# A change to a kernel

A Trainium2 kernel in raw Bass. Each change is traced through the code before it is run; then its result is given, and at the end why.

## The inputs

From the reference program:

~~~python
D_MODEL = 1024
BATCH = 1
SEQ = 256
DEPTH = 2
N_MIXERS = 2
N_A_LAYERS = (DEPTH + 1) // 2
N_B_LAYERS = DEPTH // 2
EPS = 1e-6
D_FF = ((8 * D_MODEL // 3 + 127) // 128) * 128
A_DK = 128
A_DV = 128
A_HEADS = D_MODEL // A_DK
A_CONV = 4
A_CHUNK = 64
B_HD = 64
B_HEADS = D_MODEL // B_HD
B_KV_HEADS = 4
B_WINDOW = 128
B_BLOCK = 128
DEPTH_2 = 1
HEAD_DIM = 64
ATTN_Q_HEADS = D_MODEL // (2 * HEAD_DIM)
ATTN_KV_HEADS = ATTN_Q_HEADS // 4
ATTN_GROUP = ATTN_Q_HEADS // ATTN_KV_HEADS
ATTN_WIDTH = ATTN_Q_HEADS * HEAD_DIM
KV_WIDTH = ATTN_KV_HEADS * HEAD_DIM
WINDOW = 128
BLOCK = 128
ROPE_THETA = 500000.0
ROT_DIM = HEAD_DIM // 4
RWKV_HEADS = D_MODEL // (2 * HEAD_DIM)
RWKV_WIDTH = RWKV_HEADS * HEAD_DIM
DECAY_RANK = 64
ICLR_RANK = 64
GATE_RANK = 128
N_BRANCH = 2
D_FF_2 = 4 * D_MODEL
PLE_DIM = 256
NORM_EPS = 1e-6
GN_EPS = 64e-5
O_Q = 0
O_K = O_Q + ATTN_WIDTH
O_V = O_K + KV_WIDTH
O_RWKV = O_V + KV_WIDTH
O_GATE = O_RWKV + RWKV_COLS
_drawn_inputs = setup_inputs
def setup_inputs(seed=0):
    out = dict(first_inputs(seed))
    for name, value in second_inputs(seed + 1).items():
        if name != "x":
            out[name + "_2"] = value
    return out
def setup_inputs(seed=0):
    import zlib
    import numpy as np
    out = dict(_drawn_inputs(seed))
    spreads = {}
    factors = {'ffn1_norm': 3.741,
     'ffn2_norm': 4.946,
     'a_out_norm': 4.998,
     'b_sinks': 8.577,
     'q_norm_2': 8.0,
     'k_norm_2': 8.0,
     'sink_2': 8.0,
     'w2_2': 4.435,
     'k_k_2': 4.038,
     'k_a_2': 3.266,
     'lnx_w_2': 3.857,
     'lnx_b_2': 8.0,
     'norm_ple_2': 26.328,
     'b_b_in': 6.519,
     'b_b_out': 6.877}
    for name, (base, spread) in spreads.items():
        noise = np.random.default_rng([zlib.crc32(name.encode()), seed]).standard_normal(out[name].shape)
        drawn = base * np.exp(spread * noise) if base else spread * noise
        out[name] = __import__('jax').numpy.asarray(drawn.astype(out[name].dtype))
    for name, factor in factors.items():
        out[name] = (out[name] * factor).astype(out[name].dtype)
    return out
~~~

## The kernel

This version passes the check below. Parts that the changes do not touch are left out, as marked.

~~~python
import numpy as np
import concourse.bass as bass
from concourse import mybir
F32 = mybir.dt.float32
F32R = mybir.dt.float32r
U32 = mybir.dt.uint32
ALU = mybir.AluOpType
ACT = mybir.ActivationFunctionType
AX = mybir.AxisListType
P = 128
T = 256
NB = T // P
D = 1024
KD = D // P
# ... lines 15 to 28 left out
CONST_PARTS = [
    ("ident", P), ("ones", P), ("ones_head", P), ("upto", P), ("rotate", P), ("cos", T), ("sin", T),
    ("strict_up", P), ("neg_low", P), ("band_prev", T), ("band_first", T), ("band_last", T), ("tiny", 4),
]
MASK_PARTS = [("mask_fwd", 4 * P), ("mask_bwd", 4 * P), ("merge", LEVELS * P), ("merge_t", LEVELS * P)]
def _places(parts):
    where, cols = {}, 0
    for name, n in parts:
        where[name] = (cols, cols + n)
        cols += n
    return where, cols
CONST_AT, CONST_COLS = _places(CONST_PARTS)
MASK_AT, MASK_COLS = _places(MASK_PARTS)
def constants():
# ... lines 43 to 45 left out
    c["ident"] = p == f
# ... lines 47 to 59 left out
        for half in (0, 8):
# ... lines 61 to 63 left out
    up, upi, lo, loi = p < f, p <= f, p > f, p >= f
    c["strict_up"] = up
    c["mask_fwd"] = np.concatenate([up, upi, up, upi], 1)
    c["mask_bwd"] = np.concatenate([up, loi, lo, loi], 1)
# ... lines 68 to 97 left out
N_ROWS_A, N_ROWS_B = _rows()
JOBS = [("gu0", "narrow", 11), ("down0", "wide", 11), ("a_in", "narrow", 8), ("a_out", "wide", 4),
        ("gu1", "narrow", 11), ("down1", "wide", 11), ("gu2", "narrow", 11), ("down2", "wide", 11),
        ("b_in", "narrow", 3), ("b_out", "wide", 4), ("gu3", "narrow", 11), ("down3", "wide", 11),
        ("in2", "narrow", 9), ("up_attn", "wide", 2), ("up_rwkv", "wide", 2), ("out2", "wide", 4),
        ("ff1", "narrow", 8), ("ff2", "wide", 16), ("ple", "wide", 1), ("ple_gate", "wide", 4)]
PIECE_OF, FILL_OF, COUNT_OF = {}, {}, {}
_p = _f = 0
for _name, _kind, _n in JOBS:
    PIECE_OF[_name], FILL_OF[_name], COUNT_OF[_name] = _p, _f, _n
# ... lines 108 to 114 stand in the diff
    def take(self, name, shape, dt=F32):
        n = 1
        for x in shape[1:]:
            n *= x
        n *= 1 if dt == mybir.dt.uint8 else 4
        t = self.nc.alloc_sbuf_tensor_at(name, list(shape), dt, offset=self.at)
        self.at += -(-n // 32) * 32
        assert self.at <= self.end, (name, self.at, self.end)
        return t
class Chain:
    def __init__(self, eng, sem):
        self.eng, self.sem, self.n, self.turn = eng, sem, 0, 0
# ... lines 127 to 130 left out
def repeat(eng, n, body, chain=None, links=0):
    if n == 0:
        return
    if n == 1:
        body(0)
        return
    start = chain.n if chain else 0
    with eng.Fori(0, n) as i:
        if chain:
            chain.turn = i * links
        body(i)
    if chain:
        assert chain.n - start == links, (chain.n - start, links)
        chain.turn, chain.n = 0, start + links * n
def build(nc, A, out, stop=None):
# ... lines 146 to 150 left out
    xT = fixed.take("xT", [P, KD, T])
    cst = fixed.take("cst", [P, CONST_COLS])
    msk = fixed.take("msk", [P, MASK_COLS], mybir.dt.uint8)
    cols = fixed.take("cols", [P, 2 * P])
    bcast = fixed.take("bcast", [P, 40])
    p_hi = fixed.take("p_hi", [P, 2, T], F32R)
    p_lo = fixed.take("p_lo", [P, 2, T], F32R)
# ... lines 158 to 162 left out
    full3 = fixed.take("full3", [P, 3, 2, T])
    h_at = fixed.at
    h_hi = fixed.take("h_hi", [P, KD, T], F32R)
    h_lo = fixed.take("h_lo", [P, KD, T], F32R)
    arena = fixed.at
    end = 229344
    m = Map(nc, arena, end)
    g_hi = m.take("g_hi", [P, NF, T], F32R)
# ... lines 171 to 181 stand in the diff
        a, b = CONST_AT[name]
        return cst[:, a:b]
    def mask8(name):
        a, b = MASK_AT[name]
        return msk[:, a:b]
    def column(name, i=0):
        if name in ROWS_A:
            return cols[:, ROWS_A[name][0] + i:ROWS_A[name][0] + i + 1]
        return cols[:, P + ROWS_B[name][0] + i:P + ROWS_B[name][0] + i + 1]
    ident = constant("ident")
# ... lines 192 to 195 left out
    D_ps = nc.alloc_psum_tensor("dense_ps", [P, 4, 512], F32)
    M_ps = nc.alloc_psum_tensor("mixer_ps", [P, 4, 512], F32)
    sems = {}
    def sem(name):
        if name not in sems:
            sems[name] = nc.alloc_semaphore(name)
        return sems[name]
    def alone(eng):
        eng.nop().then_inc(sem("passed"), 1)
# ... lines 205 to 207 left out
    piece_used = sem("piece_used")
    half_filled = sem("half_filled")
    dense_drained = sem("dense_drained")
    sq_ready = sem("sq_ready")
    sq_folded = sem("sq_folded")
    sq_summed = sem("sq_summed")
    gate_scaled = sem("gate_scaled")
    ss_ready = sem("ss_ready")
    rstd_ready = sem("rstd_ready")
# ... lines 217 to 223 stand in the diff
    gated = {"gu0": ("ffn1_w_gu", 0), "gu1": ("ffn2_w_gu", 0), "gu2": ("ffn1_w_gu", 1), "gu3": ("ffn2_w_gu", 1)}
    downs = {"down0": ("ffn1_w_down", 0), "down1": ("ffn2_w_down", 0), "down2": ("ffn1_w_down", 1),
             "down3": ("ffn2_w_down", 1)}
    others = {"a_in": "a_w_in", "a_out": "a_w_out", "b_in": "b_w_in", "b_out": "b_w_out", "in2": "w_in_2",
              "up_attn": "w_up_attn_2", "up_rwkv": "w_up_rwkv_2", "out2": "w_out_2", "ff1": "w_ff1_2",
              "ff2": "w_ff2_2", "ple": "w_ple_2", "ple_gate": "w_ple_gate_2"}
    STAGES = ["start", "ffn0", "mixer_a", "ffn1", "ffn2", "mixer_b", "ffn3", "final_norm", "hybrid",
              "ffn4", "ple", "finish"]
    if stop:
        STAGES = STAGES[:STAGES.index(stop) + 1] + ["finish"]
    jobs_of = {"ffn0": ["gu0", "down0"], "mixer_a": ["a_in", "a_out"], "ffn1": ["gu1", "down1"],
               "ffn2": ["gu2", "down2"], "mixer_b": ["b_in", "b_out"], "ffn3": ["gu3", "down3"],
               "hybrid": ["in2", "up_attn", "up_rwkv", "out2"], "ffn4": ["ff1", "ff2"],
# ... lines 237 to 239 left out
    pieces_of = {n: 2 * c if k == "narrow" else c for n, k, c in JOBS}
    n_pieces = PIECE_OF[jobs[-1]] + pieces_of[jobs[-1]] if jobs else 0
    NORM = {"ffn0": 0, "mixer_a": 1, "ffn1": 2, "ffn2": 3, "mixer_b": 4, "ffn3": 5, "final_norm": 6,
            "hybrid": 7, "ffn4": 8, "ple": 9}
    NORM_COL = {"ffn0": ("ffn1_norm", 0), "mixer_a": ("mix_norm", 0), "ffn1": ("ffn2_norm", 0),
# ... lines 245 to 247 left out
    BEFORE = {"mixer_a": "down0", "ffn1": "a_out", "ffn2": "down1", "mixer_b": "down2", "ffn3": "b_out",
# ... lines 249 to 251 left out
    for j in ("gu0", "gu1", "gu2", "gu3", "ff1"):
        chunk_of[j] = n_chunks
        n_chunks += COUNT_OF[j]
    LATE_SCALE = [s for s in STAGES if s in ("ffn0", "ffn1", "ffn2", "mixer_b", "ffn3", "hybrid", "ffn4")]
    stage_of = {j: s for s, js in jobs_of.items() for j in js}
    wide_jobs = [n for n, k, _ in JOBS if k == "wide"]
    x_ready = sem("x_ready")
    x_final = sem("x_final")
    def x_ready_at(stage):
        return 1 if stage == "ffn0" else 2
# ... lines 262 to 265 left out
    def wait_half(eng, job, e):
        if e == 0:
            eng.wait_ge(half_filled, wide_jobs.index(job) + 1)
        else:
            eng.wait_ge(piece_used, PIECE_OF[job] + pieces_of[job])
# ... lines 271 to 340 left out
    def inverse_pe(pe, nt_of, x, xt, y, ready, batch, last):
        for lv in range(LEVELS):
# ... lines 343 to 354 left out
            for half in range(2):
                pe.wait_ge(y_kept, 12 * batch + 2 * (lv - 1) + half + 1)
                pe.wait_ge(inv_up, 14 * batch + 2 * (lv - 1) + half + 1)
                for s_ in range(4 * half, 4 * half + 4):
# ... lines 359 to 361 left out
                    if lv < LEVELS - 1 or s_ % 4 in range(*last[1]):
                        end_ = pe.matmul(D_ps[:, half, o_], y[:, s_, :], xt[:, s_, :], start=True, stop=True)
# ... lines 364 to 369 left out
    def inverse_dve(dve, nt4_of, x, xt, batch, last):
        for lv in range(LEVELS):
            for half in range(2):
# ... lines 373 to 377 left out
                for i, (out_, name) in enumerate(((x, "merge"), (xt, "merge_t"))):
# ... lines 379 to 383 left out
                    else:
                        data = (banks(half, 1, D_ps) if i else banks(2 + half, 1))[:, a:b, :]
# ... lines 386 to 390 left out
    def mixer_a_pe(pe, run_narrow, wide):
# ... lines 392 to 399 left out
        for b in range(NB):
            last = pe.transpose(M_ps[:, 1, 16 * b:16 * b + 16], ba_fm[:, P * b:P * b + P], ident[0:16, 0:16])
# ... lines 402 to 405 left out
        pe.wait_ge(dense_drained, 2 + FILL_OF["a_in"] + COUNT_OF["a_in"])
        def group(g):
# ... lines 408 to 415 left out
            for h in range(HG):
                for b in range(NB):
                    pe.transpose(banks(0, 2)[:, 2 * h + b, :], kn[:, h, P * b:P * b + P], ident)
                    last = pe.transpose(banks(2, 2)[:, 2 * h + b, :], v_now[:, h, P * b:P * b + P], ident)
# ... lines 420 to 427 left out
            for h in range(HG):
                for b in range(NB):
                    kb = kn[:, h, P * b:P * b + P]
                    pe.matmul(banks(2, 2)[:, 2 * h + b, :], kb, kb, start=True, stop=True)
                    last = pe.matmul(banks(0, 2, D_ps)[:, 2 * h + b, :], kb, qn[:, h, P * b:P * b + P],
# ... lines 433 to 469 left out
    def mixer_a_act(act, link, narrow, splits):
        f0 = FILL_OF["a_in"]
        def conv(c, q):
# ... lines 473 to 477 left out
            for i in range(4):
                ps = D_ps[:, 2 * ((f0 + q) % 2) + i // 2, T * (i % 2):T * (i % 2) + T]
                w = cols[:, bass.ds(P + ROWS_B["a_w_conv"][0] + 72 + i + 4 * c, 1)]
# ... lines 481 to 535 left out
    def mixer_a_pool(pool):
        def group(g):
# ... lines 538 to 540 left out
            pool.tensor_copy(inv_t[:, :, :], over_mid(ident, 8)).then_inc(a_init, 1)
# ... lines 542 to 550 left out
    def mixer_a_dve(dve, link, narrow, splits, split_act):
# ... lines 552 to 554 left out
        split_act(ba_raw[:, :, :], ba_hi[:, :, 0:16], ba_lo[:, :, 0:16]).then_inc(ba_ready, 1)
        def conv(c, q):
# ... lines 557 to 565 left out
            last.then_inc(dense_drained, 1)
            dve.wait_ge(dense_drained, 2 + f0 + c + 1)
            dve.nop().then_inc(a_conv, 1)
        narrow("a_in", conv, 2, 0, 6)
        def z(c, q):
            dve.wait_ge(a_z, c + 1)
            zc = z_gate[:, 4 * c:4 * c + 4, :]
            dve.tensor_scalar(zc, zc, column("a_out_norm"), None, ALU.mult).then_inc(dense_drained, 1)
# ... lines 574 to 590 left out
        dve.nop().then_inc(a_gate[5], 1)
        dve.nop().then_inc(a_free, 1)
# ... lines 593 to 642 left out
        for half in range(2):
            k4 = slice(4 * half, 4 * half + 4)
            split_act(qkv[:, 16 + 4 * half:20 + 4 * half, :], o_hi[:, k4, :], o_lo[:, k4, :]).then_inc(a_osplit, 2)
# ... lines 646 to 699 left out
    def att_dve(dve, link, groups, small_, buf, sink, o_hi_, o_lo_, split_act, base):
# ... lines 701 to 716 left out
        for n, g in enumerate(groups):
# ... lines 718 to 728 left out
            split_act(o_, o_hi_[:, k2, t_], o_lo_[:, k2, t_]).then_inc(att_out, 1)
# ... lines 730 to 757 left out
    def mixer_b_dve(dve, link, narrow, splits, split_act, before_norm, by_rms):
        f0 = FILL_OF["b_in"]
        def body(c, q):
            ps = D_ps[:, 2 * ((f0 + q) % 2):2 * ((f0 + q) % 2) + 2, :].rearrange("p a (k t) -> p (a k) t", t=T)
            dve.tensor_tensor(qkv_b[:, 4 * c:4 * c + 4, :], ps, by_rms(4), ALU.mult).then_inc(dense_drained, 1)
            dve.wait_ge(dense_drained, 2 + f0 + c + 1)
            for i in range(4):
                last = dve.tensor_scalar(qkv_b[:, 4 * c + i, :], qkv_b[:, 4 * c + i, :], column("b_b_in", 4 * c + i),
                                         None, ALU.add)
            last.then_inc(b_qkv, 1)
        narrow("b_in", body)
        dve.wait_ge(att_vturned, 1)
        dve.tensor_copy(v_tok_b[:, :, :, :], D_ps[:, 3, :].rearrange("p (u b i) -> p u b i", u=2, b=2)).then_inc(att_vtok, 1)
# ... lines 771 to 774 left out
        for e in range(2):
# ... lines 776 to 780 left out
            last.then_inc(dense_drained, 1)
# ... lines 782 to 861 left out
    def load_lora(act):
        act.wait_ge(x_ready, 2)
        act.dma_start(lora[0:64, :, :], A["w2_2"][0].rearrange("d r c -> r d c")).then_inc(lora_loaded, 16)
        act.dma_start(lora[64:128, :, :], A["a2_2"][0].rearrange("d r c -> r d c")).then_inc(lora_loaded, 16)
        act.dma_start(g2w[:, :], A["g2_2"][0]).then_inc(lora_loaded, 16)
    def hybrid_pe(pe, run_narrow, wide):
        run_narrow("in2")
        pe.wait_ge(dense_drained, 2 + FILL_OF["in2"] + COUNT_OF["in2"])
# ... lines 870 to 987 left out
    def hybrid_pool(pool):
        pool.wait_ge(x_ready, 2)
# ... lines 990 to 992 left out
        pool.wait_ge(dense_drained, 2 + FILL_OF["in2"] + 5)
        pool.tensor_tensor(zs[:, :, :], zp[:, :, 0:T], zp[:, :, 2:T + 2], ALU.add).then_inc(c_sum, 1)
        pool.wait_ge(piece_used, PIECE_OF["in2"] + 2 * COUNT_OF["in2"])
        pool.memset(gram[:, :, :], 0.0).then_inc(c_edge, 1)
        def tile(i):
# ... lines 998 to 1000 left out
            pool.tensor_copy(xt_r[:, :, :], over_mid(ident, 8)).then_inc(r_init, 1)
        repeat(pool, 4, tile)
    def hybrid_act(act, link, narrow, splits):
# ... lines 1004 to 1007 left out
        def gates_(c, q):
            act.wait_ge(dense_drained, 2 + f0 + 5 + c + 1)
# ... lines 1010 to 1072 left out
    def hybrid_dve(dve, link, narrow, splits, split_act, by_rms):
        f0 = FILL_OF["in2"]
        def keep(c, q):
            ps = D_ps[:, 2 * ((f0 + q) % 2):2 * ((f0 + q) % 2) + 2, :].rearrange("p a (k t) -> p (a k) t", t=T)
            if c == 0:
                dve.tensor_tensor(qk[:, 0:4, :], ps, by_rms(4), ALU.mult).then_inc(dense_drained, 1)
            elif c == 1:
                dve.tensor_tensor(qk[:, 4, :], ps[:, 0, :], rstd[:, :], ALU.mult)
                dve.tensor_tensor(v_c[:, 0, :], ps[:, 1, :], rstd[:, :], ALU.mult)
                dve.tensor_tensor(zp[:, 0:2, 1:T + 1], ps[:, 2:4, :], by_rms(2), ALU.mult).then_inc(dense_drained, 1)
            else:
                dve.tensor_tensor(zp[:, 4 * c - 6:4 * c - 2, 1:T + 1], ps, by_rms(4),
                                  ALU.mult).then_inc(dense_drained, 1)
# ... lines 1086 to 1088 left out
        def gates_(c):
            ps = D_ps[:, 2 * ((f0 + 5 + c) % 2):2 * ((f0 + 5 + c) % 2) + 2, :].rearrange("p a (k t) -> p (a k) t", t=T)
            dve.tensor_tensor(gts[:, 4 * c:4 * c + 4, :], ps, by_rms(4), ALU.mult).then_inc(dense_drained, 1)
# ... lines 1092 to 1102 left out
        for c in range(4):
            narrow("in2", lambda _c, q: gates_(c), 0, 5 + c, 1)
# ... lines 1105 to 1111 left out
        for i, (a, b) in enumerate([(0, 2), (2, 4), (4, 5)]):
# ... lines 1113 to 1118 left out
        att_dve(dve, link, groups_c, small_c, buf_c, lambda g: bcast[:, g["sink"]:g["sink"] + 4], ao_hi_c, ao_lo_c,
                split_act, len(groups_b))
# ... lines 1121 to 1123 left out
        dve.nop().then_inc(r_free, 1)
        def tile(i):
            def z(k):
                return zs[:, bass.ds(4 * k + i, 1), :].rearrange("p a t -> p (a t)")
            def col(name, k=0):
                at = ROWS_A[name][0] if name in ROWS_A else P + ROWS_B[name][0]
                return cols[:, bass.ds(at + 4 * k + i, 1)]
# ... lines 1131 to 1142 left out
            for d in range(2):
                for b in range(NB):
# ... lines 1145 to 1218 left out
        for k in range(2):
            k2 = slice(2 * k, 2 * k + 2)
            split_act(zs[:, k2, :], rw_hi[:, k2, :], rw_lo[:, k2, :]).then_inc(r_split, 1)
        dve.wait_ge(r_split, 2)
        splits(2)
        for job, which in (("up_attn", 0), ("up_rwkv", 1)):
            f0 = FILL_OF[job]
            dst = merged if which == 0 else branch
            for e in range(2):
                wait_half(dve, job, e)
                ps = D_ps[:, 2 * ((f0 + e) % 2):2 * ((f0 + e) % 2) + 2, :].rearrange("p a (k t) -> p (a k) t", t=T)
                k4 = slice(4 * e, 4 * e + 4)
                dve.tensor_tensor(dst[:, k4, :], ps, gts[:, 8 * which + 4 * e:8 * which + 4 * e + 4, :],
                                  ALU.mult).then_inc(dense_drained, 1)
            splits(2 if which == 0 else 0)
        dve.wait_ge(dense_drained, 2 + FILL_OF["up_rwkv"] + 2)
        for k in range(4):
            k2 = slice(2 * k, 2 * k + 2)
            link(dve.tensor_tensor(merged[:, k2, :], merged[:, k2, :], branch[:, k2, :], ALU.add))
            split_act(merged[:, k2, :], mg_hi[:, k2, :], mg_lo[:, k2, :]).then_inc(m_ready, 1)
        splits(3)
    def ple_act(act, link, splits):
        splits(5)
        f0 = FILL_OF["ple_gate"]
        for e in range(2):
            wait_half(act, "ple_gate", e)
            ps = D_ps[:, 2 * ((f0 + e) % 2):2 * ((f0 + e) % 2) + 2, :].rearrange("p a (k t) -> p (a k) t", t=T)
            act.activation(ple_gate[:, 4 * e:4 * e + 4, :], ps, ACT.Sigmoid).then_inc(p_gate, 1)
    def ple_dve(dve, link, splits, norm):
        f0 = FILL_OF["ple"]
        for e in range(2):
            wait_half(dve, "ple", e)
            ps = D_ps[:, 2 * ((f0 + e) % 2):2 * ((f0 + e) % 2) + 2, :].rearrange("p a (k t) -> p (a k) t", t=T)
            dve.tensor_copy(ple_out[:, 4 * e:4 * e + 4, :], ps).then_inc(dense_drained, 1)
        norm("ple")
        splits(4)
        for e in range(2):
# ... lines 1256 to 1258 left out
            dve.tensor_tensor(xT[:, k4, :], xT[:, k4, :], ple_gate[:, k4, :], ALU.add).then_inc(x_final, 1)
    with nc.Block() as block:
        @block.sync
        def _(sp):
            def load_piece(p, src0, src1, turn=0):
                slot = p % RAW_SLOTS
                if p >= RAW_SLOTS:
                    sp.wait_ge(lo_ready, p - RAW_SLOTS + 1 + RAW_SLOTS * turn)
# ... lines 1267 to 1276 left out
                sp.dma_start(d0, src0).then_inc(raw_loaded[slot], 16)
                sp.dma_start(d1, src1).then_inc(raw_loaded[slot], 16)
            def load_gated(job):
                name, layer = gated[job]
                w = A[name][layer].rearrange("(k p) (s n) -> p k s n", p=P, s=2)
                p0 = PIECE_OF[job]
                def chunk(c, j, turn):
                    for r in range(2):
                        cols_ = w[:, 4 * r:4 * r + 4, :, bass.ds(c * 2 * P, 2 * P)]
                        load_piece(p0 + 2 * j + r, cols_[:, :, 0, :], cols_[:, :, 1, :], turn)
                first = 1 if p0 == 0 else 0
                if first:
                    chunk(0, 0, 0)
                    chunk(1, 1, 0)
                    sp.dma_start(mask_f32[:, :], A["masks"]).then_inc(mask_loaded, 16)
# ... lines 1292 to 1296 left out
                repeat(sp, whole, turn)
                for c in range(2 * (whole + first), n):
                    chunk(c, c, 0)
            def load_narrow(job):
                w = A[others[job]][0].rearrange("(k p) n -> p k n", p=P)
                p0, n = PIECE_OF[job], COUNT_OF[job]
                def chunk(c, j, turn):
                    for r in range(2):
                        cols_ = w[:, 4 * r:4 * r + 4, bass.ds(c * 512, 512)]
                        load_piece(p0 + 2 * j + r, cols_[:, 0:2, :], cols_[:, 2:4, :], turn)
# ... lines 1307 to 1309 left out
                repeat(sp, n // 2, turn)
                for c in range(n // 2 * 2, n):
                    chunk(c, c, 0)
            def load_wide(job):
                name, layer = downs.get(job) or (others[job], 0)
                w = A[name][layer].rearrange("(k p) n -> k p n", p=P)
                p0, n = PIECE_OF[job], COUNT_OF[job]
                def turn(t):
                    for r in range(4):
                        k = 2 * r + 8 * t
                        load_piece(p0 + r, w[bass.ds(k, 1)].rearrange("a p n -> (a p) n"),
                                   w[bass.ds(k + 1, 1)].rearrange("a p n -> (a p) n"), t)
                repeat(sp, n // 4, turn)
                for r in range(n // 4 * 4, n):
                    load_piece(p0 + r, w[2 * r], w[2 * r + 1])
            def load_rows():
# ... lines 1326 to 1330 left out
                for name in list(ROWS_A) + list(ROWS_B):
                    which, at, n = rows_of(name)
                    if name == "b_b_in":
                        v = A[name][0, 0:1024].rearrange("(c s t d) -> c s t d", c=2, s=2, t=4)
                        for c in range(2):
                            for s in range(2):
                                sp.dma_start(rows[at + 4 * c:at + 4 * c + 4, which, 64 * s:64 * s + 64],
                                             v[c, s]).then_inc(in_loaded, 16)
                                count += 1
                        sp.dma_start(rows[at + 8:at + 12, which, :],
                                     A[name][0, 1024:1536].rearrange("(r e) -> r e", e=P)).then_inc(in_loaded, 16)
                        count += 1
                        continue
                    if name in ("q_norm_2", "k_norm_2"):
                        for s in range(2):
                            sp.dma_start(rows[at:at + 1, which, 64 * s:64 * s + 64], A[name]).then_inc(in_loaded, 16)
                            count += 1
                        continue
                    ap = A[name]
                    names = "abcd"[:len(ap.shape)]
                    flat = ap if len(ap.shape) == 1 else ap.rearrange(
                        " ".join(names) + " -> (" + " ".join(names) + ")")
# ... lines 1353 to 1364 stand in the diff
                at += n
            with nc.allow_non_contiguous_dma(reason="the last 16 columns of w_in"):
                sp.dma_start(ba_raw[:, :, :],
                             A["a_w_in"][0, :, 4096:4112].rearrange("(k p) n -> p k n", p=P)).then_inc(in_loaded, 16)
            for s in STAGES:
                for j in jobs_of.get(s, []):
                    {"gu": load_gated}.get(j[:2], load_wide if kind_of[j] == "wide" else load_narrow)(j)
            sp.wait_ge(out_kept, NB)
            for b in range(NB):
                sp.dma_start(out[0, b * P:(b + 1) * P, :], y_tok[:, b, :]).then_inc(out_stored, 16)
            sp.wait_ge(out_stored, 16 * NB)
        @block.tensor
        def _(pe):
# ... lines 1378 to 1381 left out
            def narrow(job):
                p0, f0 = PIECE_OF[job], FILL_OF[job]
                h0 = h_before(stage_of[job])
                def chunk(j, turn, first=False):
                    pair = (f0 + j) % 2
                    pe.wait_ge(dense_drained, f0 + j + 1 + 2 * turn)
                    for r in range(2):
                        p = p0 + 2 * j + r
                        pe.wait_ge(lo_ready, p + 1 + 4 * turn)
                        for k in range(4):
                            kt = 4 * r + k
                            if first and kt % 2 == 0:
                                pe.wait_ge(h_ready, h0 + kt // 2 + 1)
                            for nt in range(4):
                                def part(w):
                                    return w[:, p % 2, 512 * k + P * nt:512 * k + P * nt + P]
                                o = D_ps[:, 2 * pair + nt // 2, T * (nt % 2):T * (nt % 2) + T]
                                last = three(o, part(w_hi), part(w_lo), h_hi[:, kt, :], h_lo[:, kt, :],
                                             start=kt == 0 and nt % 2 == 0, stop=kt == KD - 1 and nt % 2 == 1)
                        if r == 0:
                            last.then_inc(piece_used, 1)
                            if first and stage_of[job] in LATE_SCALE:
                                norm(stage_of[job])
                    last.then_inc(piece_used, 1)
                return chunk
            def run_narrow(job):
                n = COUNT_OF[job]
                chunk = narrow(job)
# ... lines 1410 to 1418 left out
            def wide(job, mh, ml, ready=None):
                p0, f0, n = PIECE_OF[job], FILL_OF[job], COUNT_OF[job]
                pe.wait_ge(dense_drained, f0 + 2)
                for r in range(n):
                    p = p0 + r
# ... lines 1424 to 1430 left out
                    for k, nt in order:
                        kt = 2 * r + k
                        pair = (f0 + nt // 4) % 2
                        o = D_ps[:, 2 * pair + nt % 4 // 2, T * (nt % 2):T * (nt % 2) + T]
# ... lines 1435 to 1437 left out
                                     start=kt == 0 and nt % 2 == 0, stop=kt == 2 * n - 1 and nt % 2 == 1)
                        if final and k == 1 and nt == 3:
                            last.then_inc(half_filled, 1)
                    last.then_inc(piece_used, 1)
            def norm(stage):
# ... lines 1443 to 1459 stand in the diff
                    norm(s)
                if s in ("ffn0", "ffn1", "ffn2", "ffn3", "ffn4"):
                    up, down = jobs_of[s]
                    run_narrow(up)
                    wide(down, g_hi, g_lo, (g_ready, chunk_of[up]))
                elif s == "mixer_a":
                    mixer_a_pe(pe, run_narrow, wide)
                elif s == "mixer_b":
                    mixer_b_pe(pe, run_narrow, wide)
                elif s == "hybrid":
                    hybrid_pe(pe, run_narrow, wide)
                elif s == "ple":
                    wide("ple", p_hi, p_lo)
                    norm(s)
                    wide("ple_gate", h_hi, h_lo, (h_ready, h_before("ple")))
            pe.wait_ge(x_final, 2)
            for b in range(NB):
                for k in range(KD):
                    last = pe.transpose(M_ps[:, (k // 4) + 2 * b, P * (k % 4):P * (k % 4) + P],
                                        xT[:, k, P * b:P * b + P], ident)
                last.then_inc(out_turned, 1)
# ... lines 1481 to 1488 stand in the diff
                    pool.wait_ge(sq_ready, 2 * n + half + 1)
                    k = 4 * half
                    pool.tensor_tensor(sq[:, k:k + 2, :], sq[:, k:k + 2, :], sq[:, k + 2:k + 4, :],
                                       ALU.add).then_inc(sq_folded, 1)
                    pool.wait_ge(sq_folded, 5 * n + 2 * half + 1)
                    pool.tensor_tensor(sq[:, k, :], sq[:, k, :], sq[:, k + 1, :], ALU.add).then_inc(sq_folded, 1)
                pool.wait_ge(sq_folded, 5 * n + 4)
# ... lines 1496 to 1502 stand in the diff
        @block.scalar
        def _(act):
            link = Chain(act, sem("act_chain"))
            ahead = [0]
            def split_hi(turn=0, q=0):
# ... lines 1508 to 1511 left out
                if p >= SPLIT_SLOTS:
                    act.wait_ge(piece_used, p - SPLIT_SLOTS + 1 + 4 * turn)
                if p in HEAD_PIECES:
                    assert isinstance(turn, int)
# ... lines 1516 to 1520 left out
            def splits(n):
                n = min(n, n_pieces - ahead[0])
                def turn(t):
                    for q in range(4):
                        split_hi(t, q)
                repeat(act, n // 4, turn)
                ahead[0] += n // 4 * 4
                for _ in range(n % 4):
                    split_hi()
                    ahead[0] += 1
            def narrow(job, body, links=0, first=0, n=None):
                n, p0 = n or COUNT_OF[job], PIECE_OF[job] + 2 * first
                def turn(t):
                    for q in range(2):
                        split_hi(t, 2 * q)
                        split_hi(t, 2 * q + 1)
                        act.wait_ge(piece_used, p0 + 2 * q + 2 + 4 * t)
                        body(2 * t + q, q)
                repeat(act, n // 2, turn, link, links)
# ... lines 1540 to 1549 stand in the diff
                for half in range(2):
                    if fill is None:
                        act.wait_ge(x_ready, x_ready_at(stage))
                    else:
                        act.wait_ge(dense_drained, 2 + fill + half + 1)
                    act.activation(sq[:, 4 * half:4 * half + 4, :], xT[:, 4 * half:4 * half + 4, :],
                                   ACT.Square).then_inc(sq_ready, 1)
                    if half == 0 and stage in BEFORE:
                        splits(1)
# ... lines 1559 to 1562 left out
            act.wait_ge(const_loaded, 16)
            splits(2)
            for s in STAGES[1:-1]:
                norm(s)
                if s in ("ffn0", "ffn1", "ffn2", "ffn3", "ffn4"):
                    up, down = jobs_of[s]
                    f0 = FILL_OF[up]
                    def body(c, q):
                        act.wait_ge(gate_scaled, chunk_of[up] + c + 1)
                        act.activation(act2[:, q, :, :], act2[:, q, :, :], ACT.Silu).then_inc(act_ready, 1)
                    def body_relu(c, q):
                        act.wait_ge(dense_drained, 2 + f0 + c)
                        for b in range(2):
                            act.activation(act2[:, b, :, :],
# ... lines 1577 to 1583 stand in the diff
                elif s == "mixer_b":
                    mixer_b_act(act, link, narrow, splits)
                elif s == "hybrid":
                    hybrid_act(act, link, narrow, splits)
                elif s == "ple":
                    ple_act(act, link, splits)
            for b in range(NB):
# ... lines 1591 to 1594 left out
        def _(dve):
# ... lines 1596 to 1610 left out
            def splits(n):
                n = min(n, n_pieces - ahead[0])
                def turn(t):
                    for q in range(4):
                        split_lo(t, q)
                repeat(dve, n // 4, turn)
                ahead[0] += n // 4 * 4
                for _ in range(n % 4):
                    split_lo()
                    ahead[0] += 1
            def narrow(job, body, links=0, first=0, n=None):
                n, p0 = n or COUNT_OF[job], PIECE_OF[job] + 2 * first
                def turn(t):
                    for q in range(2):
                        split_lo(t, 2 * q)
                        split_lo(t, 2 * q + 1)
                        dve.wait_ge(piece_used, p0 + 2 * q + 2 + 4 * t)
                        body(2 * t + q, q)
                repeat(dve, n // 2, turn, link, 2 * links)
# ... lines 1630 to 1639 stand in the diff
            def times_w(stage, halves=(0, 1)):
                name, c0 = NORM_COL[stage]
                for j in [2 * e + i for e in halves for i in range(2)]:
                    for k in (2 * j, 2 * j + 1):
                        last = dve.tensor_scalar(full3[:, j % 3, k % 2, :], xT[:, k, :], column(name, c0 + k), None,
                                                 ALU.mult)
                    link(last)
                    split_act(full3[:, j % 3, :, :], h_hi[:, 2 * j:2 * j + 2, :],
                              h_lo[:, 2 * j:2 * j + 2, :]).then_inc(h_ready, 1)
            def norm(stage, to_h=True):
# ... lines 1650 to 1652 left out
                if stage in LATE_SCALE:
                    return
                if not to_h:
                    for k in range(KD):
                        last = dve.scalar_tensor_tensor(out=xT[:, k, :], in0=xT[:, k, :], scalar=column(name, c0 + k),
                                                        in1=rstd[:, :], op0=ALU.mult, op1=ALU.mult)
                    last.then_inc(x_ready, 1)
                    dve.wait_ge(x_ready, x_ready_at("hybrid"))
                    return
                for j in range(6):
                    last = None
                    if j >= 2:
                        i = j - 2
                        dve.tensor_tensor(h_lo[:, 2 * i:2 * i + 2, :], full3[:, i % 3, :, :],
                                          h_hi[:, 2 * i:2 * i + 2, :].bitcast(F32),
                                          ALU.subtract).then_inc(h_ready, 1)
                    if j < 4:
                        for k in (2 * j, 2 * j + 1):
                            last = dve.scalar_tensor_tensor(out=full3[:, j % 3, k % 2, :], in0=xT[:, k, :],
                                                            scalar=column(name, c0 + k), in1=rstd[:, :],
                                                            op0=ALU.mult, op1=ALU.mult)
                    if 1 <= j < 5:
                        i = j - 1
                        last = dve.tensor_copy(h_hi[:, 2 * i:2 * i + 2, :], full3[:, i % 3, :, :])
                    if last is not None:
                        link(last)
            def before_norm(stage, e):
                dve.wait_ge(dense_drained, 2 + fill_before(stage) + e + 1)
                times_w(stage, (e,))
            def next_stage(s):
                return STAGES[STAGES.index(s) + 1]
            def residual(job, scale):
                f0 = FILL_OF[job]
                for e in range(2):
                    pair = 2 * ((f0 + e) % 2)
                    wait_half(dve, job, e)
                    x2 = xT[:, 4 * e:4 * e + 4, :].rearrange("p k t -> p (k t)")
                    dve.scalar_tensor_tensor(out=x2, in0=D_ps[:, pair:pair + 2, :].rearrange("p a n -> p (a n)"),
                                             scalar=scale, in1=x2, op0=ALU.mult, op1=ALU.add).then_inc(dense_drained, 1)
                    if next_stage(stage_of[job]) in LATE_SCALE:
                        before_norm(next_stage(stage_of[job]), e)
# ... lines 1694 to 1718 stand in the diff
                    f0, c0 = FILL_OF[up], chunk_of[up]
                    def body(c, q):
                        lower, upper = (D_ps[:, 2 * ((f0 + q) % 2) + i, :].rearrange("p (k t) -> p k t", t=T)
                                        for i in range(2))
                        dve.tensor_tensor(act2[:, q, :, :], lower, by_rms(2), ALU.mult).then_inc(gate_scaled, 1)
                        dve.tensor_tensor(full2[:, q, :, :], upper, by_rms(2), ALU.mult).then_inc(dense_drained, 1)
                        dve.wait_ge(dense_drained, 2 + f0 + c + 1)
                        dve.wait_ge(act_ready, chunk_of[up] + c + 1)
                        link(dve.tensor_tensor(full2[:, q, :, :], act2[:, q, :, :], full2[:, q, :, :], ALU.mult))
                        k = bass.ds(2 * c, 2)
                        split_act(full2[:, q, :, :], g_hi[:, k, :], g_lo[:, k, :]).then_inc(g_ready, 1)
                    def body_square(c, q):
                        for b in range(2):
                            dve.wait_ge(act_ready, chunk_of[up] + 2 * c + b + 1)
                            link(dve.tensor_tensor(full2[:, b, :, :], act2[:, b, :, :], by_rms(2), ALU.mult))
                            ins = dve.tensor_tensor(full2[:, b, :, :], full2[:, b, :, :], full2[:, b, :, :], ALU.mult)
                            if b:
                                ins.then_inc(dense_drained, 1)
                                dve.wait_ge(dense_drained, 2 + f0 + c + 1)
                            else:
                                link(ins)
# ... lines 1740 to 1746 stand in the diff
                    residual(down, 1.0 if up == "ff1" else 0.5)
                elif s == "mixer_a":
                    mixer_a_dve(dve, link, narrow, splits, split_act)
                    residual("a_out", 1.0)
                elif s == "mixer_b":
                    mixer_b_dve(dve, link, narrow, splits, split_act, before_norm, by_rms)
                elif s == "hybrid":
                    hybrid_dve(dve, link, narrow, splits, split_act, by_rms)
                    residual("out2", 1.0)
                elif s == "ple":
                    ple_dve(dve, link, splits, norm)
            if STAGES[-2] != "ple":
                dve.wait_ge(dense_drained, 2 + FILL_OF[jobs[-1]] + 2)
                dve.nop().then_inc(x_final, 2)
# ... lines 1761 to 1766 left out
def kernel(**inputs):
# ... lines 1768 to 1772 left out
    A = {k[3:]: nc.dram_tensor(k, a.shape, mybir.dt.from_np(a.dtype), kind="ExternalInput").ap()
         for k, a in arrays.items()}
    out = nc.dram_tensor("out_0", (1, T, D), F32, kind="ExternalOutput").ap()
    build(nc, A, out)
    r = run_bass_kernel_spmd(nc, [arrays], core_ids=[0])
    return r.results[0]["out_0"]
~~~

## The check

Each version is built for the chip and then run in the instruction-level simulator with its race detector on. The run must end, and the outputs must be finite and agree with the reference within bounds. A version can fail by a data race, a semaphore race, a deadlock, NaN or inf, wrong values, a read of memory that it has not written, or a refusal by the build. The simulator fills memory that was never written with NaN and refuses most reads of bytes that still belong to an earlier tile.

## Change 1, to the kernel above

~~~diff
--- before.py
+++ after.py
@@ -108,7 +108,7 @@
     _p += 2 * _n if _kind == "narrow" else _n
     _f += _n if _kind == "narrow" else 2
 PIECES = _p
-IN_DMAS = 36
+IN_DMAS = 34
 class Map:
     def __init__(self, nc, at, end):
         self.nc, self.at, self.end = nc, at, end
@@ -171,11 +171,11 @@
     g_lo = m.take("g_lo", [P, NF, T], F32R)
     act2 = m.take("act2", [P, 2, 2, T])
     full2 = m.take("full2", [P, 2, 2, T])
+    mask_f32 = m.take("mask_f32", [P, MASK_COLS])
     m = Map(nc, arena, end)
     rows = m.take("rows", [P, 2, P])
     x_tok = m.take("x_tok", [P, NB, D])
     p_tok = m.take("p_tok", [P, NB, 2 * P])
-    mask_f32 = m.take("mask_f32", [P, MASK_COLS])
     m = Map(nc, arena, end)
     y_tok = m.take("y_tok", [P, NB, D])
     def constant(name):
@@ -217,7 +217,7 @@
     h_ready = sem("h_ready")
     act_ready = sem("act_ready")
     g_ready = sem("g_ready")
-    const_loaded, in_loaded = sem("const_loaded"), sem("in_loaded")
+    x_loaded, const_loaded, in_loaded = sem("x_loaded"), sem("const_loaded"), sem("in_loaded")
     start_turned = sem("start_turned")
     mask_loaded, mask_kept = sem("mask_loaded"), sem("mask_kept")
     out_turned, out_kept, out_stored = sem("out_turned"), sem("out_kept"), sem("out_stored")
@@ -1353,12 +1353,13 @@
                     sp.dma_start(rows[at:at + n, which, :], flat.rearrange("(r e) -> r e", e=P)).then_inc(in_loaded, 16)
                     count += 1
                 return count
+            for b in range(NB):
+                sp.dma_start(x_tok[:, b, :], A["x"][0, b * P:(b + 1) * P, :]).then_inc(x_loaded, 16)
             sp.dma_start(cst[:, :], A["consts"]).then_inc(const_loaded, 16)
             for b in range(NB):
-                sp.dma_start(x_tok[:, b, :], A["x"][0, b * P:(b + 1) * P, :]).then_inc(in_loaded, 16)
                 sp.dma_start(p_tok[:, b, :], A["p_2"][0, 0, b * P:(b + 1) * P, :]).then_inc(in_loaded, 16)
             n_rows = load_rows()
-            assert n_rows == IN_DMAS - 9, n_rows
+            assert n_rows == IN_DMAS - 7, n_rows
             at = 0
             for name, n in (("a_A_log", 8), ("a_dt_bias", 8), ("b_sinks", 16), ("sink_2", 8)):
                 sp.dma_start(bcast[:, at:at + n], A[name].to_broadcast((P, n))).then_inc(in_loaded, 16)
@@ -1443,17 +1444,19 @@
                 pe.wait_ge(sq_summed, NORM[stage] + 1)
                 pe.matmul(M_ps[:, 0, 0:T], ones, sq[:, 0, :], start=True, stop=True).then_inc(ss_ready, 1)
             pe.wait_ge(const_loaded, 16)
-            pe.wait_ge(in_loaded, 16 * IN_DMAS)
+            pe.wait_ge(x_loaded, 16 * NB)
             for b in range(NB):
                 for k in range(KD):
                     bank = M_ps if k < 4 else D_ps
                     last = pe.transpose(bank[:, k % 4, P * b:P * b + P], x_tok[:, b, P * k:P * k + P], ident)
             last.then_inc(start_turned, 1)
+            pe.wait_ge(in_loaded, 16 * IN_DMAS)
+            pe.wait_ge(x_ready, 1)
             for b in range(NB):
                 for k in range(2):
-                    pe.transpose(D_ps[:, k, T + P * b:T + P * b + P], p_tok[:, b, P * k:P * k + P], ident)
+                    pe.transpose(M_ps[:, 1, T * k + P * b:T * k + P * b + P], p_tok[:, b, P * k:P * k + P], ident)
             for i, n in enumerate((N_ROWS_A, N_ROWS_B)):
-                last = pe.transpose(D_ps[:, 2 + i, T:T + n], rows[0:n, i, :], ident[0:n, 0:n])
+                last = pe.transpose(M_ps[:, 2 + i, T:T + n], rows[0:n, i, :], ident[0:n, 0:n])
             last.then_inc(start_turned, 1)
             for s in STAGES[1:-1]:
                 if s not in LATE_SCALE and s != "ple":
@@ -1481,8 +1484,6 @@
         @block.gpsimd
         def _(pool):
             pool.wait_ge(const_loaded, 16)
-            pool.wait_ge(mask_loaded, 16)
-            pool.tensor_copy(msk[:, :], mask_f32[:, :]).then_inc(mask_kept, 1)
             for s in STAGES[1:-1]:
                 n = NORM[s]
                 for half in range(2):
@@ -1496,7 +1497,10 @@
                 pool.tensor_tensor(sq[:, 0, :], sq[:, 0, :], sq[:, 4, :], ALU.add).then_inc(sq_summed, 1)
                 pool.wait_ge(sq_summed, n + 1)
                 pool.nop().then_inc(sq_folded, 1)
-                if s == "mixer_a":
+                if s == "ffn0":
+                    pool.wait_ge(mask_loaded, 16)
+                    pool.tensor_copy(msk[:, :], mask_f32[:, :]).then_inc(mask_kept, 1)
+                elif s == "mixer_a":
                     mixer_a_pool(pool)
                 elif s == "hybrid":
                     hybrid_pool(pool)
@@ -1540,10 +1544,10 @@
                 ahead[0] += n // 2 * 4
                 if n % 2:
                     split_hi(0, 0)
+                    act.wait_ge(piece_used, p0 + 2 * n)
+                    body(n - 1, (n - 1) % 2)
                     split_hi(0, 1)
                     ahead[0] += 2
-                    act.wait_ge(piece_used, p0 + 2 * n)
-                    body(n - 1, (n - 1) % 2)
             def norm(stage):
                 n = NORM[stage]
                 fill = fill_before(stage)
@@ -1577,7 +1581,12 @@
                                            D_ps[:, 2 * ((f0 + q) % 2) + b, :].rearrange("p (k t) -> p k t", t=T),
                                            ACT.Relu).then_inc(act_ready, 1)
                     act.preload_act_table(ACT.Silu)
-                    narrow(up, body if up != "ff1" else body_relu)
+                    if up == "ff1":
+                        narrow(up, body_relu, 0, 0, 6)
+                        for c in (6, 7):
+                            narrow(up, lambda _c, _q: body_relu(c, c % 2), 0, c, 1)
+                    else:
+                        narrow(up, body)
                     splits(pieces_of[down] - 1)
                 elif s == "mixer_a":
                     mixer_a_act(act, link, narrow, splits)
@@ -1630,10 +1639,10 @@
                 ahead[0] += n // 2 * 4
                 if n % 2:
                     split_lo(0, 0)
+                    dve.wait_ge(piece_used, p0 + 2 * n)
+                    body(n - 1, (n - 1) % 2)
                     split_lo(0, 1)
                     ahead[0] += 2
-                    dve.wait_ge(piece_used, p0 + 2 * n)
-                    body(n - 1, (n - 1) % 2)
             def split_act(full, hi, lo):
                 link(dve.tensor_copy(hi, full))
                 return dve.tensor_tensor(lo, full, hi.bitcast(F32), ALU.subtract)
@@ -1694,25 +1703,27 @@
                 splits(1)
             def by_rms(n):
                 return over_mid(rstd[:, :], n)
+            dve.wait_ge(start_turned, 1)
+            dve.tensor_copy(xT[:, 0:4, :], M_ps[:, :, 0:T])
+            dve.tensor_copy(xT[:, 4:8, :], D_ps[:, :, 0:T]).then_inc(x_ready, 1)
+            dve.wait_ge(x_ready, 1)
+            dve.nop().then_inc(dense_drained, 2)
             dve.wait_ge(start_turned, 2)
-            for half, bank in enumerate((M_ps, D_ps)):
-                last = dve.tensor_copy(xT[:, 4 * half:4 * half + 4, :], bank[:, :, 0:T])
-            last.then_inc(x_ready, 1)
-            link(dve.tensor_copy(cols[:, 0:N_ROWS_A], D_ps[:, 2, T:T + N_ROWS_A]))
-            link(dve.tensor_copy(cols[:, P:P + N_ROWS_B], D_ps[:, 3, T:T + N_ROWS_B]))
-            link(dve.tensor_copy(full3[:, 0, :, :], D_ps[:, 0:2, T:2 * T]))
-            split_act(full3[:, 0, :, :], p_hi[:, :, :], p_lo[:, :, :]).then_inc(dense_drained, 2)
-            dve.wait_ge(dense_drained, 2)
-            if "ffn0" in LATE_SCALE:
-                dve.wait_ge(x_ready, 1)
-                times_w("ffn0")
-            splits(2)
+            dve.tensor_copy(cols[:, 0:N_ROWS_A], M_ps[:, 2, T:T + N_ROWS_A])
+            link(dve.tensor_copy(cols[:, P:P + N_ROWS_B], M_ps[:, 3, T:T + N_ROWS_B]))
+            times_w("ffn0", (0,))
+            splits(1)
+            times_w("ffn0", (1,))
+            splits(1)
+            dve.wait_ge(h_ready, 4)
+            link(dve.tensor_copy(full3[:, 0, :, :], M_ps[:, 1, :].rearrange("p (k t) -> p k t", t=T)))
+            link(split_act(full3[:, 0, :, :], p_hi[:, :, :], p_lo[:, :, :]))
             for s in STAGES[1:-1]:
                 if s == "hybrid":
                     times_w(s)
                 if s != "ple":
                     norm(s, s != "final_norm")
-                if s == "ffn0":
+                if s == "mixer_a":
                     dve.wait_ge(mask_kept, 1)
                 if s in ("ffn0", "ffn1", "ffn2", "ffn3", "ffn4"):
                     up, down = jobs_of[s]
@@ -1740,7 +1751,9 @@
                             k = bass.ds(4 * c + 2 * b, 2)
                             split_act(full2[:, b, :, :], g_hi[:, k, :], g_lo[:, k, :]).then_inc(g_ready, 1)
                     if up == "ff1":
-                        narrow(up, body_square, 5)
+                        narrow(up, body_square, 5, 0, 6)
+                        for c in (6, 7):
+                            narrow(up, lambda _c, _q: body_square(c, c % 2), 0, c, 1)
                     else:
                         narrow(up, body, 2)
                     splits(pieces_of[down] - 1)
~~~

### Trace

1. The hunks in order.
- `IN_DMAS` goes from 36 to 34.
- `mask_f32` moves from the start map (`rows`, `x_tok`, `p_tok`) to the FFN map, after `full2`.
- New semaphore `x_loaded`.
- SP: the two `x_tok` loads go first and count on `x_loaded`; the assert becomes `IN_DMAS - 7`.
- PE start: x transposes wait on `x_loaded`; p and row transposes wait on `in_loaded` and `x_ready`, and write `M_ps` banks 1, 2, 3.
- Pool: the `msk` copy moves behind the ffn0 fold.
- ACT `narrow`, odd tail: `body` now stands between `split_hi(0, 0)` and `split_hi(0, 1)`.
- ACT ff1: six chunks in the loop, chunks 6 and 7 as odd tails.
- DVE `narrow`: same tail reorder.
- DVE start: reordered, reads `M_ps`, a nop posts `dense_drained` 2.
- `mask_kept` wait moves to mixer_a.
- DVE ff1: six chunks plus two tails.

2. DMA counts. Before: 27 rows + 2 x + 2 p + 4 `bcast` + 1 `ba_raw` = 36. After: 34, and 34 - 7 = 27, so the assert holds. `pe.wait_ge(in_loaded, 16 * IN_DMAS)` is 544 and `x_loaded` 32, each the full count of its semaphore.

3. Space. `mask_f32` holds 1024 + 2·LEVELS·128 floats. The counts `14 * batch` and `12 * batch` in `inverse_pe` suggest LEVELS = 7, so 11264 bytes. The FFN map with ff1's 32 tiles is 2 × 32768 + 2 × 4096 + 11264 = 84992 bytes. `zp`, `zs`, `gts` and `qk` of the hybrid stage come to roughly 50 KB before its other tiles, so the arena is not small, but `arena` is set by lines left out and the total cannot be formed. In its new place the mask shares no bytes with `g_hi`, `g_lo`, `act2`, `full2`, nor with the start map (1024 + 8192 + 2048 bytes).

4. Mask lifetime. Can a mixer buffer overwrite `mask_f32` before Pool has copied it? Pool copies after `mask_loaded` 16; DVE runs `dve.wait_ge(mask_kept, 1)` after `norm("mixer_a")`. PE's a_in matmuls need `h_ready` from that norm, which needs `sq_summed` 2; Pool increments that in the mixer_a trip, on instructions queued behind the copy. The explicit completion signal is `mask_kept`, and DVE passes it before its own mixer writes and before any read of `msk`. The old wait at ffn0 guarded `g_hi` and `g_lo`, and that overlap is gone. ACT's first mixer writes are partly left out.

5. PSUM at the start. PE rewrites `M_ps` banks 1 to 3 after `x_ready` 1. That increment rides on the second DVE copy (`D_ps`); the `M_ps` copy precedes it on the same queue, which the Trainium skill ("PSUM — Partial Sum Buffer") describes as strict FIFO. ACT's Square and `times_w` depend on the same increment for `xT[:, 0:4, :]`. Bank 1 receives columns 0:128, 128:256, 256:384, 384:512 for (k, b), and DVE reads it as `p (k t)`, shape [P, 2, T], matching the old layout. `cols` is read from banks 2 and 3 at `T:T + n`, where PE wrote, after `start_turned` 2. `dense_drained` 2 comes from a nop, but behind `dve.wait_ge(x_ready, 1)`, so `D_ps` is fully read. The late read of bank 1 can overlap the norm matmul into `M_ps[:, 0, 0:T]`, but that is a different bank.

6. `full3` slot 0. `times_w` uses slots 0, 1, 2, 0 for j = 0 to 3; each j has two links, so slot 0's reader at j = 0 is several linked instructions back. The p copy overwrites slot 0 after `dve.wait_ge(h_ready, 4)`, the fourth split's increment. That closes it.

7. New order at the DVE start: deadlock? DVE posts `h_ready` 2, splits piece 0, posts `h_ready` 4, splits piece 1. `split_lo` of pieces 0 and 1 depends on ACT's `splits(2)`, which follows only `const_loaded`. PE needs `lo_ready` 1 with `h_ready` 1 and 2, then `norm` (`sq_summed` 1, fed by `x_ready`), then `lo_ready` 2 with `h_ready` 3 and 4. All arrive. `ahead` is 2 on entering gu0, as before.

8. Tail reorder, gu0 with n = 11, p0 = 0. Five turns split pieces 2 to 21. The tail splits 22 (needs `piece_used` 21), waits `piece_used` 22, runs the body for chunk 10, splits 23. Piece 22 opens down0, and PE first does `pe.wait_ge(dense_drained, f0 + 2)` with f0 = 11, value 13, met once chunk 9 drains (2 + 10 = 12) and chunk 10 drains (13). The body posts 13 without needing piece 23. Split 23 needs `piece_used` 22, already met. The wait 22 depends on pieces 20 and 21, split earlier, so no cycle forms. In the hybrid tails the later split is of the next chunk's second piece, and PE reaches it only after the first.

9. ff1 on DVE: the link count. Chunks 6 and 7 pass `links=0` with n = 1, so `repeat` returns at `n == 0` and asserts nothing. The loop call is `repeat(dve, 3, turn, link, 10)`: per chunk, b = 0 links the product, the square and the split (3), b = 1 links the product and the split (2), 5 in all. The assert holds. After the loop `chain.turn` is 0 and `chain.n` is start + 30, so the static links continue correctly.

10. ff1 tails: indices. With first = 6, p0 = P + 12, the wait is P + 14, the end of chunk 6; first = 7 waits P + 16. `ahead` is P + 14 after the loop; the tails split P + 14 to P + 17, the same eight-chunk total as before. The lambdas run inside the `for`, so `c` is right, and the bank pair `(f0 + c % 2) % 2` matches PE's `(f0 + j) % 2`.

11. ff1 tails: hazards. ACT `body_relu(6)` writes `act2` after `dense_drained >= 2 + f0 + 6`, posted by chunk 5's b = 1 square, after both `act2` reads. DVE's body 6 needs `act_ready` from ACT's body 6, which needs split P + 14 (`piece_used` P + 13) and `piece_used` P + 14. PE chunk 7 waits `dense_drained` f0 + 8, equal to chunk 5's drain, then `lo_ready` for P + 14, split before the body. P + 15 follows body 6 on both engines. Every wait is met. `full2[:, 0]` at the start of a tail body is written after chunk 5's or 6's later linked instructions and a split.

12. Legality. The new instructions are fp32 transposes into PSUM, DVE copies with one PSUM input, and a Pool copy in SBUF; each is allowed for its engine. The nop on `dense_drained` is the only increment until PE's chunk 0 is drained, so the waits at 1 and 2 have one source.

13. Weighing. No printed line gives a fault. The open points are the FFN map total and unseen mixer writes over the new mask bytes. The riskiest new access is PE's rewrite of `M_ps` banks 1 to 3, closed by `pe.wait_ge(x_ready, 1)`, followed by the reuse of `full3` slot 0, closed by `dve.wait_ge(h_ready, 4)`. The version is expected to pass.

Verdict before the run: it passes the check (chance of passing: 72 in 100).

### Result

The version passed the check.

## Why change 1 passed

A near version failed with a data race:

~~~text
PsumBankConflict: PSUM bank conflict (core 0): PE WRITE(mixer_ps) and the earlier DVE READ(mixer_ps) both use PSUM bank 4, partitions 0-31, and nothing orders them: the earlier instruction is DVE instruction #1 and engine PE is only synchronized with DVE instructions through #0.
Prior Instruction I-11739 : DVE TensorCopy wait:S[start_turned]>=1 out=[dt.float32@xT_52_set:[[2048, 128], [1, 1024]]] in=[dt.float32@mixer_ps_set:[[2048, 128], [512, 4], [1, 256]]] 
[cut]
~~~

From that version to this one (the hunks that bear on the fault; 4 others are left out):

~~~diff
--- before.py
+++ after.py
@@ -1452,7 +1452,8 @@
             last.then_inc(start_turned, 1)
             pe.wait_ge(in_loaded, 16 * IN_DMAS)
+            pe.wait_ge(x_ready, 1)
             for b in range(NB):
                 for k in range(2):
-                    pe.transpose(M_ps[:, k, T + P * b:T + P * b + P], p_tok[:, b, P * k:P * k + P], ident)
+                    pe.transpose(M_ps[:, 1, T * k + P * b:T * k + P * b + P], p_tok[:, b, P * k:P * k + P], ident)
             for i, n in enumerate((N_ROWS_A, N_ROWS_B)):
                 last = pe.transpose(M_ps[:, 2 + i, T:T + n], rows[0:n, i, :], ident[0:n, 0:n])
@@ -1714,5 +1716,6 @@
             times_w("ffn0", (1,))
             splits(1)
-            link(dve.tensor_copy(full3[:, 0, :, :], M_ps[:, 0:2, T:2 * T]))
+            dve.wait_ge(h_ready, 4)
+            link(dve.tensor_copy(full3[:, 0, :, :], M_ps[:, 1, :].rearrange("p (k t) -> p k t", t=T)))
             link(split_act(full3[:, 0, :, :], p_hi[:, :, :], p_lo[:, :, :]))
             for s in STAGES[1:-1]:
~~~

The exposed place is the kernel's start. The first x transposes fill `M_ps[:, k % 4, ...]`, all four banks, and DVE reads them with `dve.tensor_copy(xT[:, 0:4, :], M_ps[:, :, 0:T])` after `start_turned` 1. The change then sends the p and row transposes into `M_ps` as well.

The near version put only `pe.wait_ge(in_loaded, 16 * IN_DMAS)` before them. That counts DMAs and says nothing of DVE. The message names the earlier instruction I-11739, DVE's copy from `mixer_ps` into `xT` waiting on `start_turned>=1`, and says PE was synchronized only "through #0". The PE write is not printed. It is likely the p transpose into `M_ps[:, k, T + P * b:...]` with k = 0, `mixer_ps` following the four banks of `dense_ps`.

Those columns start at 256 and the read covers 0:256, but the rule goes by bank and quadrant. The Trainium skill, "PSUM — Partial Sum Buffer", states that two engines in one bank and quadrant collide even at disjoint columns, and the message agrees.

`pe.wait_ge(x_ready, 1)` closes it. The increment rides on the `D_ps` copy, which follows the `M_ps` copy on DVE's in-order queue. Moving p to bank 1 also keeps DVE's late read away from the norm matmul into `M_ps[:, 0, 0:T]`; that pair alone was not run. Nothing here ran on a chip.

The trace in hindsight. Step 5 decided it: it tied PE's rewrite of `M_ps` banks 1 to 3 to `pe.wait_ge(x_ready, 1)`, the line the near version lacked, and step 13 ranked it first.

Step 12's count of the `dense_drained` increments is correct and stands. Step 4 overstates the old overlap in naming `g_lo`: by step 3's own sizes the old `mask_f32` lay at bytes 11264 to 22528 of the arena, inside `g_hi` alone. 

Step 3 guessed LEVELS = 7 and left `arena` open; the pass settles that the space fits. Steps 4, 7, 8 and 11 rested on left-out lines (ACT's mixer writes, `split_lo`, `SPLIT_SLOTS`, `link`); the run shows no race or deadlock there in the simulator.

To carry over. When a change splits one start signal into two phases and sends later TensorE writes into a PSUM tensor that VectorE is still reading, check per bank, not per column range, that PE waits on an increment attached to that read or to a later compute instruction of the same engine, or on one that follows a wait or an explicit drain covering that read; an increment on a trailing nop with no such wait or drain before it is not a completion signal.
